# A change to a kernel

A Trainium2 kernel in raw Bass. Each change is traced through the code before it is run; then its result is given, and at the end why.

## The inputs

From the reference program:

~~~python
D_MODEL = 1024
BATCH = 1
SEQ = 256
DEPTH = 1
PLE_DIM = 256
MIX_WIDTH = D_MODEL
HG_WIDTH = D_MODEL // 2
HG_HEADS = 4
HG_DK = HG_WIDTH // HG_HEADS
HG_DV = HG_WIDTH // HG_HEADS
HG_CHUNK = 64
SB_WIDTH = MIX_WIDTH - HG_WIDTH
SB_HEADS = 8
SB_DH = SB_WIDTH // SB_HEADS
SB_BLOCK = 128
D_FF = -(-8 * D_MODEL // (3 * 256)) * 256
IN_COLS = 4 * HG_WIDTH + 3 * SB_WIDTH
EPS = 1e-6
D_MIX = D_MODEL
D_LRU = D_MIX // 2
LRU_HEADS = 8
LRU_HEAD_DIM = D_LRU // LRU_HEADS
CONV_WIDTH = 4
LRU_C = 8.0
D_GLA = D_MIX - D_LRU
GLA_HEADS = 4
GLA_DV = D_GLA // GLA_HEADS
GLA_DK = GLA_DV // 2
GLA_GATE_RANK = 16
GLA_GATE_NORM = 16.0
GLA_CHUNK = 64
N_GROUPS = 4
EXPERTS_PER_GROUP = 8
N_EXPERTS = N_GROUPS * EXPERTS_PER_GROUP
TOP_K = 2
D_EXPERT = D_MODEL // 2
MOE_BLOCK = 256
D_IN_PROJ = 2 * D_LRU + 2 * GLA_HEADS * GLA_DK + 2 * D_GLA + GLA_GATE_RANK
_drawn_inputs = setup_inputs
def setup_inputs(seed=0):
    out = dict(first_inputs(seed))
    for name, value in second_inputs(seed + 1).items():
        if name != "x":
            out[name + "_2"] = value
    return out
def setup_inputs(seed=0):
    import zlib
    import numpy as np
    out = dict(_drawn_inputs(seed))
    spreads = {}
    factors = {'conv_b_2': 3.393,
     'lru_br_2': 23.312,
     'lru_bi_2': 7.56,
     'gla_ba_2': 8.0,
     'b_coarse_2': 28.581,
     'b_fine_2': 8.0}
    for name, (base, spread) in spreads.items():
        noise = np.random.default_rng([zlib.crc32(name.encode()), seed]).standard_normal(out[name].shape)
        drawn = base * np.exp(spread * noise) if base else spread * noise
        out[name] = __import__('jax').numpy.asarray(drawn.astype(out[name].dtype))
    for name, factor in factors.items():
        out[name] = (out[name] * factor).astype(out[name].dtype)
    return out
~~~

## The kernel

This version passes the check below. Parts that the changes do not touch are left out, as marked.

~~~python
from contextlib import ExitStack
import concourse.bass as bass
from concourse import mybir
F32 = mybir.dt.float32
F32R = mybir.dt.float32r
I32 = mybir.dt.int32
U32 = mybir.dt.uint32
ALU = mybir.AluOpType
ACT = mybir.ActivationFunctionType
AX = mybir.AxisListType
P = 128
EPS = 1e-6
# ... lines 13 to 15 left out
def build_program(nc, d, out):
    T, D = d["x"].shape[1:]
    KT = D // P
    TT = T // P
    D_FF = d["w_down"].shape[1]
# ... lines 21 to 23 left out
    HW = d["hg_out_norm"].shape[1]
# ... lines 25 to 44 left out
    CH = 2048
    assert (T, D, DE, NE) == (256, 1024, 512, 32) and HW == 512
    ctx = ExitStack()
    with ctx:
        def sb(name, shape, dt=F32):
            return ctx.enter_context(nc.sbuf_tensor(name, shape, dt))
# ... lines 51 to 85 left out
        for engine, steps in (
                ("act_a", (("gain_ready", 1), ("x_hi", 8), ("hT_ready", 4), ("vec_ready", 2), ("pT_ready", 1), ("lb_ready", 2),
                           ("csig_ready", 1), ("hg_sig", 4), ("vtok_ready", 4),
                           ("half_kept", 2 * (levels - 1)), ("a_ready", 8),
                           ("pp_out", 4))),
# ... lines 91 to 97 stand in the diff
                           ("sx_ready", 8), ("hg_mul", 2), ("mix_out", 4),
                           ("h1_ready", 4), ("r_sq", 1), ("yss", 1), ("h2_ready", 4),
                           ("h3_ready", 4))),
                ("dve_b", (("gs_ready", 1), ("lam_v", 3), ("conv0", 8), ("gs2_ready", 1), ("conv1", 8), ("ls_ready", 1),
# ... lines 102 to 108 stand in the diff
                ("pool_a", (("lv_zero", 1),)),
                ("pe_a", (("gT_done", 1), ("xT_done", 4), ("vT_done", 1), ("pT_done", 1), ("vtok_done", 4), ("z_done", 8),
# ... lines 111 to 121 left out
        def sem(name):
            name, _ = shared.get(name, (name, 0))
            if name not in sems:
                sems[name] = ctx.enter_context(nc.semaphore(name))
            return sems[name]
# ... lines 127 to 141 left out
        hT = sb("hT", [P, KT * T])
        mixin = sb("mixin", [P, KT * T])
# ... lines 144 to 146 left out
        SV4 = sb("SV4", [P, TT * HW])
# ... lines 148 to 152 left out
        xk = R24[:, 2 * KT * T:3 * KT * T]
# ... lines 154 to 157 left out
        ones = sb("ones", [P, T])
# ... lines 159 to 186 left out
        bank = [ctx.enter_context(nc.psum_tensor(f"bank{i}", [P, 512], F32)) for i in range(4)]
        acc = ctx.enter_context(nc.psum_tensor("acc", [P, 4, 512], F32))
        bank += [acc[:, i, :] for i in range(4)]
        def tile(region, k, n=1):
            return region[:, k * T:(k + n) * T]
        def half(region, k, t):
            return region[:, k * T + t * P:k * T + (t + 1) * P]
# ... lines 194 to 204 left out
        def upto(name, value=1):
            _, before = shared.get(name, (name, 0))
            return sem(name), value + before
        def signal_free(e, engine):
            for name in FREE[engine]:
                e.drain().then_inc(sem(name), 1)
# ... lines 211 to 218 left out
        HALF = CH // 2
# ... lines 220 to 265 left out
        def act_dense(act, layer, dst, func=ACT.Copy):
# ... lines 267 to 282 left out
        def act_source(act, name, src, at, ready):
            for b in range(4):
                ready(b)
                act.activation(tile(R24_r[:, at[0]:at[0] + KT * T], 2 * b, 2), tile(src, 2 * b, 2),
                               ACT.Copy).then_inc(sem(f"{name}_src_hi"), 1)
        def dve_source(dve, name, src, at):
            for b in range(4):
                dve.wait_ge(*upto(f"{name}_src_hi", b + 1))
                dve.tensor_tensor(tile(R24_r[:, at[1]:at[1] + KT * T], 2 * b, 2),
                                  tile(src, 2 * b, 2),
                                  tile(R24_r[:, at[0]:at[0] + KT * T], 2 * b, 2).bitcast(F32),
                                  ALU.subtract).then_inc(sem(f"{name}_src_lo"), 1)
# ... lines 295 to 321 left out
        def act_square(act, name, b, src, dst):
            act.activation(tile(dst, 2 * b, 2), src, ACT.Square).then_inc(sem(f"{name}_sq"), 1)
        def act_root(act, name, src, width):
            act.wait_ge(*upto(f"{name}_ss"))
            act.activation(rms_of(name), src, ACT.Sqrt, bias=epsc[:, :],
                           scale=1.0 / width).then_inc(sem(f"{name}_rms"), 1)
# ... lines 328 to 342 left out
        def dve_rinv(dve, name):
            dve.wait_ge(*upto(f"{name}_rms"))
            dve.reciprocal(rms_of(name), rms_of(name)).then_inc(sem(f"{name}_rinv"), 1)
# ... lines 346 to 356 left out
        og_rms, og_scale = rms[:, 0:T], acc[:, :, 0:T]
# ... lines 358 to 360 left out
        er = [SV4[:, 0:512], SV4[:, 512:1024]]
# ... lines 362 to 365 left out
        lsx = SV4
# ... lines 367 to 375 left out
        lru = sb("lru", [P, 4 * HT])
# ... lines 377 to 382 stand in the diff
        rt = V4
        rs = vrow[:, 96:P]
# ... lines 385 to 389 left out
        iotc = brow[:, TT * NE:TT * NL]
        xsT = [xs_low[:, 0:5 * SLOTS + WIN], xs_high[:, 0:3 * SLOTS + WIN]]
        xs_view = [bass.AP(x.tensor, x.offset, [list(x.ap[0]), [SLOTS, n], [1, SLOTS + WIN]])
                   for x, n in zip(xsT, (5, KT - 5))]
# ... lines 394 to 400 stand in the diff
        within = pT[:, 0:NWIN]
# ... lines 402 to 409 left out
        slot_ix, past = SV4[:, 384:384 + NO * NWIN], SV4[:, 384 + NO * NWIN:384 + 2 * NO * NWIN]
# ... lines 411 to 417 left out
        hidT, yb = SV4[:, 0:P], SV4[:, P:P + 256]
# ... lines 419 to 440 left out
        NF = D_FF // 256
        ada_w = d["w_ada_2"][0].rearrange("(k p) n -> p k n", p=P)
        ADA_B = 6 * D // CH
# ... lines 444 to 447 left out
        ADA_REST = [(b, k) for k in range(KT) for b in range(1, ADA_B)]
# ... lines 449 to 458 left out
        def _(sp):
# ... lines 460 to 482 left out
            def ada_rest(m):
                b, k = ADA_REST[m]
                if m >= 2:
# ... lines 486 to 519 stand in the diff
                         ).then_inc(sem("pproj_full"), 16)
            sp.wait_ge(*upto("wout1_lo0", 4))
            sp.wait_ge(*upto("wout1_lo1", 4))
            sp_dense(sp, pgate)
            sp.wait_ge(*upto("gate_lo", NF))
            sp.wait_ge(*upto("up_lo", NF))
            sp.wait_ge(*upto("bd_zero", 2))
            for dst, w in ((wrb, "lru_wr_2"), (wib, "lru_wi_2")):
                wv = d[w][0].rearrange("(n two) i j -> two i n j", two=2)
                for r in range(2):
                    sp.dma_start(dst[r * 64:(r + 1) * 64, :].rearrange("p (n j) -> p n j", j=P)
# ... lines 531 to 556 left out
            sp.dma_start(wv[:, :, 0:NG], d["w_coarse_2"][0].rearrange("(k p) n -> p k n", p=P)
                          ).then_inc(sem("rw_in"), 16)
            sp.dma_start(wv[:, :, NG:NL], d["w_fine_2"][0].rearrange("(k p) n -> p k n", p=P)
                          ).then_inc(sem("rw_in"), 16)
            sp.dma_start(bcf[:, 0:NG], d["b_coarse_2"]).then_inc(sem("rw_in"), 16)
            sp.dma_start(bcf[:, NG:NL], d["b_fine_2"]).then_inc(sem("rw_in"), 16)
# ... lines 563 to 585 left out
            sp.wait_ge(*upto("og_rows"))
# ... lines 587 to 592 stand in the diff
            sp.wait_ge(*upto("tbl_ready"))
            def expert(i, par):
# ... lines 595 to 616 left out
        def _(pool):
            pool.memset(ones[:, :], 1.0).then_inc(sem("ones_set"), 1)
# ... lines 619 to 628 left out
                               ).then_inc(sem("ident_set"), 1)
# ... lines 630 to 721 left out
            pool.wait_ge(*upto("rw_in", 16 * 4))
# ... lines 723 to 725 left out
            for dst, per_tile in ((wg, gs[:, KT:2 * KT]), (cm, modT[:, 3 * KT:4 * KT])):
                pool.tensor_tensor(dst.rearrange("p (k n) -> p k n", k=KT),
                                   wcf[:, 0:KT * NL].rearrange("p (k n) -> p k n", k=KT),
                                   per_tile.unsqueeze(2).to_broadcast([P, KT, NL]), ALU.mult
                                   ).then_inc(sem("router"), 1)
# ... lines 731 to 736 left out
            pool.wait_ge(*upto("mix2_ready", 3))
# ... lines 738 to 748 stand in the diff
                                          min_val=0, max_val=NWIN)
                with pool.If(windows > 0):
# ... lines 751 to 754 left out
                    def gather(w, first=False):
# ... lines 756 to 758 left out
                        if first:
# ... lines 760 to 774 left out
        def _(act):
# ... lines 776 to 786 left out
            act.activation(vec[:, 0:KT], bank[4][:, 0:KT], ACT.Copy).then_inc(sem("gain_ready"), 1)
            act.wait_ge(*upto("gain_ready"))
            for k in range(KT):
                act.wait_ge(*upto("xT_done", k // 2 + 1))
                act.activation(tile(R24_r, k), bank[XT_BANKS[k // 2]][:, (k % 2) * T:(k % 2 + 1) * T],
                               ACT.Copy, scale=v("attn_pre_norm", k)).then_inc(sem("x_hi"), 1)
# ... lines 793 to 803 left out
            act.activation(vec[:, KT:NV], bank[4][:, P + KT:P + NV], ACT.Copy).then_inc(sem("vec_ready"), 1)
# ... lines 805 to 807 left out
            act.activation(rms_of("n1"), bank[7][:, 0:T], ACT.Sqrt, bias=epsc[:, :],
                           scale=1.0 / D).then_inc(sem("n1_rms"), 1)
# ... lines 810 to 815 left out
            act.activation(pT[:, :], bank[5][:, :], ACT.Copy).then_inc(sem("pT_ready"), 1)
# ... lines 817 to 839 left out
            def soft(n):
                step, part = n // 2, slice(n % 2 * 1536, n % 2 * 1536 + 1536)
                if step == 0:
                    act.wait_ge(*upto("z_out", SB_HEADS))
                    act.activation(lb_[:, part], zb[:, part], ACT.Abs).then_inc(sem("sp"), 1)
# ... lines 845 to 850 left out
                                       ).then_inc(sem("sp"), 1)
# ... lines 852 to 857 left out
                                       ).then_inc(sem("sp"), 1)
# ... lines 859 to 880 left out
            act.activation(mod_row(0), bank[ADA_BANK[0]][:, :], ACT.Copy).then_inc(sem("ada_row"), 1)
# ... lines 882 to 893 left out
            for b in range(2):
                act.wait_ge(*upto("osb_done", b + 1))
                for m in range(2):
                    k = 2 * b + m
                    act.activation(tile(R24_r, HT + k), bank[2 + b][:, m * T:(m + 1) * T], ACT.Copy,
                                   scale=v("sb_out_norm", k)).then_inc(sem("wout1_src_hi"), 1)
# ... lines 900 to 905 left out
            act.activation(slot_r[6], slot[0], ACT.Copy).then_inc(sem("gate_hi"), 1)
            act.wait_ge(*upto("up_full", 16))
            act.activation(slot_r[8], slot[1], ACT.Copy).then_inc(sem("up_hi"), 1)
# ... lines 909 to 919 left out
            for b in range(4):
                act.wait_ge(*upto("h1_ready", b + 1))
                for k in range(2 * b, 2 * b + 2):
                    act.activation(tile(R24_r[:, SRC_HI[0]:SRC_HI[0] + KT * T], k), tile(hT, k), ACT.Copy,
                                   scale=v("ffn_pre_norm", k)).then_inc(sem("ffn_src_hi"), 1)
                act_square(act, "nffn", b, tile(hT, 2 * b, 2), uT)
            act_root(act, "nffn", bank[7][:, 0:T], D)
            def ffn_parts(i, last):
                act.wait_ge(*upto("gate_done", i + 1))
                if not last:
                    act.wait_ge(*upto("gate_full", i * 16 + 32))
                    act.activation(slot_r[6], slot[0], ACT.Copy).then_inc(sem("gate_hi"), 1)
# ... lines 932 to 935 left out
                act.activation(slot_r[10], slot[4], ACT.Copy).then_inc(sem("down_hi"), 1)
                act.wait_ge(*upto("hid_ready", i + 1))
                act.activation(T4_r[:, 0:512], S4[:, 512:1024], ACT.Copy).then_inc(sem("hid_hi"), 1)
                if not last:
                    act.wait_ge(*upto("up_full", i * 16 + 32))
                    act.wait_ge(*upto("up_done", i + 1))
                    act.activation(slot_r[8], slot[1], ACT.Copy).then_inc(sem("up_hi"), 1)
# ... lines 943 to 952 left out
            act.activation(rms_of("nfpost"), rms_of("nfpost"), ACT.Sqrt, bias=epsc[:, :],
                           scale=1.0 / D).then_inc(sem("nfpost_rms"), 1)
# ... lines 955 to 987 left out
            for b in range(1, ADA_B):
                act.wait_ge(*upto("ada_summed", b))
                act.activation(mod_row(b), bank[ADA_BANK[b]][:, :], ACT.Copy).then_inc(sem("ada_row"), 1)
# ... lines 991 to 1005 left out
            act.activation(glr[:, :], bank[4][0:GATE_RANK, 0:T], ACT.Copy).then_inc(sem("glr_out"), 1)
# ... lines 1007 to 1021 left out
            act.activation(e2[0], b64, ACT.Exp, scale=IG).then_inc(sem("ge_ready"), 1)
            act.activation(e2[1], b64, ACT.Exp, scale=-IG).then_inc(sem("ge_ready"), 1)
            for n in range(2):
                act.wait_ge(*upto("gd_ready", 2 * n + 2))
                act.activation(er[n], er[n], ACT.Exp, scale=IG).then_inc(sem("ge_ready"), 1)
# ... lines 1027 to 1036 left out
            act.activation(th, T4[:, :], ACT.Tanh, scale=-1.0).then_inc(sem("lru_th"), 1)
# ... lines 1038 to 1047 left out
            for b in range(2):
                act.wait_ge(*upto("gelu_in", b + 1))
                act.activation(tile(gel, 2 * b, 2), tile(gel, 2 * b, 2), ACT.Tanh,
                               scale=SQRT_2_OVER_PI).then_inc(sem("gelu_tanh"), 1)
            for b in range(2):
# ... lines 1053 to 1055 left out
                act.activation(tile(XC, 2 * b, 2), bank[2 + b][:, :], ACT.Copy).then_inc(sem("og_out"), 1)
# ... lines 1057 to 1063 left out
            act.activation(og_rms, bank[6][:, T:2 * T], ACT.Sqrt, bias=epsc[:, :], scale=1.0 / P
                           ).then_inc(sem("og_rms"), 1)
# ... lines 1066 to 1068 left out
            def wout2_hi(b):
                act.wait_ge(*upto("mix2_ready", max(1, b)))
                act.activation(tile(R24_r, 2 * b, 2), tile(mixin, 2 * b, 2), ACT.Copy
# ... lines 1072 to 1081 left out
            for b in range(4):
                act.wait_ge(*upto("x2_ready", 2 * b + 2))
                act_square(act, "nffn2", b, tile(hT, 2 * b, 2), xk)
            act.wait_ge(*upto("nffn2_ss"))
            act.activation(rs[:, 18:18 + TT], bank[0][:, 64:64 + TT], ACT.Sqrt, bias=epsc[:, :],
                           scale=1.0 / D).then_inc(sem("nffn2_rms"), 1)
# ... lines 1088 to 1097 stand in the diff
            act.activation(rs[:, 8:8 + TT], rs[:, 8:8 + TT], ACT.Exp).then_inc(sem("e21_ready"), 1)
            act.wait_ge(*upto("gt2_rows"))
            act.activation(gt2band, bank[2][:, 0:256], ACT.Copy).then_inc(sem("gt2_band"), 1)
            act.wait_ge(*upto("slots_set"))
            for n, at in enumerate((12, 13, 7, 8)):
                for t in range(TT):
                    act.activation(slot_diag[n * TT + t], ident[:, :],
                                   ACT.Copy, scale=rs[:, at * TT + t:at * TT + t + 1]
                                   ).then_inc(sem("slot_diag"), 1)
            act.wait_ge(*upto("mx_ready", 3))
            for k in range(KT):
                act.wait_ge(*upto("xs_done", k + 1))
                act.activation(xs_tile(k), bank[k % 2][:, :], ACT.Identity, scale=gain_x[:, k:k + 1],
                               bias=shift_x[:, k:k + 1]).then_inc(sem("xs_out"), 1)
            act.wait_ge(*upto("tbl_ready"))
            def expert(i, par):
                windows = act.value_load(tbl[0:1, bass.ds(i * NBUF + (NW_AT + par), 1)],
                                         min_val=0, max_val=NWIN)
                with act.If(windows > 0):
                    before = act.value_load(tbl[0:1, bass.ds(i * NBUF + (WB_AT + par), 1)],
                                            min_val=0, max_val=MAXWIN)
                    def window(now):
# ... lines 1120 to 1123 left out
                        act.activation(
                            hidT.rearrange("p (c s) -> p c s", c=2),
                            bank[2][:, 0:T].rearrange("p (c s) -> p c s", c=2)
                            [:, :, 2 * WIN:P], ACT.Copy).then_inc(sem("ht_out"), 1)
                        act.wait_ge(*upto("y_scaled", now))
                        act.activation(yp_hi, yb, ACT.Copy).then_inc(sem("yp_hi"), 1)
# ... lines 1130 to 1140 left out
            for t in range(TT):
                act.activation(scrap[:, t * D:(t + 1) * D].rearrange("p (g n) -> p g n", g=4),
                               acc[:, :, t * 256:(t + 1) * 256], ACT.Square,
                               accum_out=rs[:, 20 + t:21 + t]).then_inc(sem("fin_ss"), 1)
            act.wait_ge(*upto("fin_ss", TT))
            act.activation(rs[:, 22:22 + TT], rs[:, 20:20 + TT], ACT.Sqrt, bias=epsc[:, :],
                           scale=1.0 / D).then_inc(sem("fin_rms"), 1)
        @block.tensor
        def _(pe):
# ... lines 1150 to 1320 left out
            def down(i, first, last):
                pe.wait_ge(*upto("down_lo", i + 1))
                pe.wait_ge(*upto("hid_lo", i + 1))
                for k in range(2):
                    x_hi, x_lo = T4_r[:, k * T:(k + 1) * T], T4_r[:, 512 + k * T:512 + (k + 1) * T]
                    for m in range(KT):
                        o = bank[2 + m // 2][:, (m % 2) * T:(m % 2 + 1) * T]
                        c = slice(k * D + m * P, k * D + (m + 1) * P)
                        pe.matmul(o, slot_r[10][:, c], x_hi,
                                  start=(first and k == 0 and m % 2 == 0), stop=False,
                                  skip_group_check=True)
                        pe.matmul(o, slot_r[10][:, c], x_lo, start=False, stop=False,
                                  skip_group_check=True)
# ... lines 1334 to 1349 left out
            pe.drain().then_inc(sem("y_done"), 1)
# ... lines 1351 to 1353 left out
            pe.wait_ge(*upto("hid_ready", NF))
# ... lines 1355 to 1366 left out
            pe.wait_ge(*upto("ada_mac", len(ADA_REST)))
            pe.wait_ge(*upto("pgate_out1", 2))
            for b in range(1, ADA_B):
                for j in range(4):
                    mm = pe.matmul(bank[ADA_BANK[b]][32 * j:32 * j + 32, :], ones[:, 0:32],
                                   ada_sum[b][:, j * 512:(j + 1) * 512], start=True, stop=True,
                                   skip_group_check=True)
# ... lines 1374 to 1457 left out
            for h in range(GLA_HEADS):
                mm = pe.matmul(og_scale[:, h, :], pick[h * 32:(h + 1) * 32, :],
                               og_rms[h * 32:(h + 1) * 32, :], start=True, stop=True)
            mm.then_inc(sem("og_rows"), 1)
            def wout2_half(j, ks):
                w_hi, w_lo = (slot_r[n] for n in wout2[4][2 * j:2 * j + 2])
                for t in range(2):
                    for k in ks:
                        if t == 0:
                            pe.wait_ge(*upto("wout2_src_lo", k // 2 + 1))
                        c = slice(k * 256 + t * P, k * 256 + (t + 1) * P)
                        o = bank[2 + j][:, t * T:(t + 1) * T]
                        lo_k = tile(T4_r, k) if k < HT else tile(R24_r, KT + k)
                        pe.matmul(o, w_hi[:, c], tile(R24_r, k), start=(k == 0 and t == 0), stop=False,
                                  skip_group_check=True)
                        pe.matmul(o, w_hi[:, c], lo_k, start=False, stop=False, skip_group_check=True)
                        mm = pe.matmul(o, w_lo[:, c], tile(R24_r, k), start=False, stop=(k == KT - 1),
                                       skip_group_check=True)
                return mm
            for j in range(2):
                pe.wait_ge(*upto(f"wout2_lo{j}", 2))
# ... lines 1479 to 1488 stand in the diff
                pe.wait_ge(*upto("x2_ready", 2 * b + 2))
                for k in range(2 * b, 2 * b + 2):
                    for t in range(TT):
                        mm = pe.matmul(bank[t][:, 0:NL], half(hT, k, t), wg[:, k * NL:(k + 1) * NL],
                                       start=(k == 0), stop=(k == KT - 1), skip_group_check=True)
                return mm
            def token_sums(b):
                for k in range(2 * b, 2 * b + 2):
                    for t in range(TT):
                        mm = pe.matmul(acc[:, b, t * T + (k % 2) * P:t * T + (k % 2 + 1) * P],
                                       half(hT, k, t), ident[:, :],
# ... lines 1500 to 1528 stand in the diff
                               ones[:, 0:WIN], gt2_diag[:, k * P:(k + 1) * P], start=True, stop=True)
# ... lines 1530 to 1532 left out
            pe.matmul(bank[1][0:NE, 3 * NE:3 * NE + 1], A0, ones[:, 0:1], start=True, stop=False)
            pe.matmul(bank[1][0:NE, 3 * NE:3 * NE + 1], A1, ones[:, 0:1], start=False, stop=True)
            pe.matmul(bank[1][:, 0:NE], tri_lt[:, :], A0, start=True, stop=True)
            pe.matmul(bank[1][:, NE:2 * NE], ones[:, 0:P], A0, start=True, stop=False)
            pe.matmul(bank[1][:, NE:2 * NE], tri_lt[:, :], A1, start=False, stop=True)
            pe.matmul(bank[1][:, 2 * NE:3 * NE], ones[:, 0:P], A0, start=True, stop=False)
# ... lines 1539 to 1554 stand in the diff
                    pe.matmul(bank[2][0:NE, 0:3], tri_lt[0:NE, 0:NE], counts3, start=True, stop=True
                              ).then_inc(sem("before_done"), 1)
                if k == 6:
                    pe.wait_ge(*upto("perm_set", 2))
                    pe.matmul(bank[3][:, 0:NV5 * NO + 1], ones[0:NE, 0:P], permv, start=True, stop=True
# ... lines 1560 to 1567 left out
            for n in range(4 * TT):
                mm = pe.matmul(bank[2 + n // 4][:, (n % 4) * P:(n % 4 + 1) * P], ones[:, 0:P],
                               slot_diag[n], start=True, stop=True)
            mm.then_inc(sem("slot_rows"), 1)
            def combine(last=False):
                for t in range(TT):
                    for part in (yp_hi, yp_lo):
                        for g in range(P // WIN):
                            band = slice(g * WIN, (g + 1) * WIN)
                            mm = pe.matmul(bank[4 + g][:, t * 256:(t + 1) * 256],
                                           oh[band, t * P:(t + 1) * P], part[band, :], start=False,
                                           stop=last and t == TT - 1 and part is yp_lo,
                                           skip_group_check=True)
# ... lines 1581 to 1633 left out
        def _(dve):
            signal_free(dve, "dve")
            dve.wait_ge(*upto("gain_ready"))
            for k in range(KT):
                dve.wait_ge(*upto("x_hi", k // 2 * 2 + 2))
                dve.scalar_tensor_tensor(
# ... lines 1640 to 1642 left out
                    op0=ALU.mult, op1=ALU.subtract).then_inc(sem("x_lo"), 1)
# ... lines 1644 to 1646 left out
            dve.tensor_tensor(small[:, 0:4], vec[:, g:g + HT], vec[:, g + HT:g + 2 * HT],
                              ALU.subtract).then_inc(sem("lbd_ready"), 1)
            dve.wait_ge(*upto("n1_rms"))
            dve.reciprocal(rms_of("n1"), rms_of("n1")).then_inc(sem("n1_rinv"), 1)
# ... lines 1651 to 1783 left out
            for b in range(2):
                dve.wait_ge(*upto("wout1_src_hi", 4 + 2 * b))
                for m in range(2):
                    k = 2 * b + m
                    dve.scalar_tensor_tensor(
                        out=tile(R24_r[:, KT * T:2 * KT * T], HT + k), in0=bank[2 + b][:, m * T:(m + 1) * T],
                        scalar=v("sb_out_norm", k), in1=tile(R24_r, HT + k).bitcast(F32),
                        op0=ALU.mult, op1=ALU.subtract).then_inc(sem("wout1_src_lo"), 1)
# ... lines 1792 to 1837 left out
            def ffn_source(b):
                for k in range(2 * b, 2 * b + 2):
                    dve.wait_ge(*upto("ffn_src_hi", k + 1))
                    dve.scalar_tensor_tensor(out=tile(src_lo, k), in0=tile(hT, k),
                                             scalar=v("ffn_pre_norm", k), in1=tile(src_hi, k).bitcast(F32),
                                             op0=ALU.mult, op1=ALU.subtract).then_inc(sem("ffn_src_lo"), 1)
# ... lines 1844 to 1849 left out
            def ada_mac(m, a, z):
                b, k = ADA_REST[m]
                raw, total, c = ada_raw[m % 2][:, a:z], ada_sum[b][:, a:z], csil[:, k:k + 1]
                dve.wait_ge(*upto(f"ada_raw{m % 2}", 16 * (m // 2 + 1)))
                if k == 0:
                    ins = dve.tensor_scalar(total, raw, c, None, ALU.mult)
                else:
                    dve.wait_ge(*upto("ada_mac", m - 1))
                    ins = dve.scalar_tensor_tensor(out=total, in0=raw, scalar=c, in1=total,
                                                   op0=ALU.mult, op1=ALU.add)
                if z == CH:
                    ins.then_inc(sem("ada_mac"), 1)
            def ffn_parts(i, last):
                dve.wait_ge(*upto("gate_done", i + 1))
# ... lines 1864 to 1876 stand in the diff
                dve.tensor_tensor(S4[:, 512:1024], S4[:, 0:512], bank[1][:, :], ALU.mult
# ... lines 1878 to 1892 left out
            dve.tensor_tensor(lru[:, HT:2 * HT], lru[:, HT:2 * HT], lru[:, 0:HT], ALU.subtract
# ... lines 1894 to 1949 left out
            def proj2_source(b):
                for k in range(2 * b, 2 * b + 2):
                    dve.wait_ge(*upto("proj2_src_hi", k + 1))
                    dve.scalar_tensor_tensor(out=tile(src_lo, k), in0=tile(uT, k), scalar=modT[:, k:k + 1],
                                             in1=tile(src_hi, k).bitcast(F32), op0=ALU.add,
                                             op1=ALU.subtract).then_inc(sem("proj2_src_lo"), 1)
# ... lines 1956 to 1979 left out
            dve.scalar_tensor_tensor(out=ls, in0=ls, scalar=0.0, in1=lsx[:, 512:1024], op0=ALU.min,
                                     op1=ALU.subtract).then_inc(sem("ls_ready"), 1)
# ... lines 1982 to 2072 left out
            dve.wait_ge(*upto("og_rms"))
            dve.reciprocal(og_rms, og_rms).then_inc(sem("og_rinv"), 1)
            dve_lo(dve, wout2, 0, 1)
            def wout2_lo(b):
                dst = tile(T4_r, 2 * b, 2) if b < 2 else tile(R24_r, KT + 2 * b, 2)
                dve.wait_ge(*upto("wout2_src_hi", b + 1))
                dve.tensor_tensor(dst, tile(mixin, 2 * b, 2), tile(R24_r, 2 * b, 2).bitcast(F32),
                                  ALU.subtract).then_inc(sem("wout2_src_lo"), 1)
# ... lines 2081 to 2100 left out
            dve.tensor_tensor(shift_x, shift_x, mx[:, 2 * KT:3 * KT], ALU.add).then_inc(sem("mx_ready"), 1)
            dve.tensor_tensor(gain_x, gain_x, mx[:, 3 * KT:4 * KT], ALU.add).then_inc(sem("mx_ready"), 1)
            dve.wait_ge(*upto("mx_ready", 2))
            dve.scalar_tensor_tensor(out=gain_x, in0=gain_x, scalar=1.0, in1=mx[:, 4 * KT:5 * KT],
                                     op0=ALU.add, op1=ALU.mult).then_inc(sem("mx_ready"), 1)
            def x2(c):
                i, j = divmod(c, 2)
                dve.wait_ge(*upto(f"wout2_done{j}", i + 1))
                for m in range(2):
                    k = 2 * c + m
                    dve.scalar_tensor_tensor(out=tile(hT, k), in0=bank[2 + j][:, m * T:(m + 1) * T],
# ... lines 2112 to 2125 stand in the diff
                steps[0] += 1
                dve.wait_ge(*upto("route", steps[0]))
            def tab(at, n=NE):
                return rt[:, at:at + TT * n].rearrange("p (t n) -> p t n", t=TT)
            def val(i):
                return rs[:, i * TT:(i + 1) * TT]
            def over(i, n):
                return val(i).unsqueeze(2).to_broadcast([P, TT, n])
# ... lines 2134 to 2139 left out
            dve.reciprocal(val(9), val(9)).then_inc(sem("nffn2_rinv"), 1)
            dve.wait_ge(*upto("nffn2_rinv"))
            dve.wait_ge(*upto("crow_out"))
            for t in range(TT):
                dve.scalar_tensor_tensor(out=lgv[:, t, :], in0=bank[t][:, 0:NL], scalar=rs[:, 18 + t:19 + t],
                                         in1=crow, op0=ALU.mult, op1=ALU.add).then_inc(sem("lg_out"), 1)
            dve.wait_ge(*upto("lg_out", TT))
# ... lines 2147 to 2150 left out
            def first_of(eq, iota, dst, n, i, same=ALU.is_equal):
                step(dve.scalar_tensor_tensor(out=eq, in0=eq, scalar=-1000.0, in1=iota,
                                              op0=ALU.mult, op1=ALU.add))
                step(dve.tensor_reduce(val(i), eq, AX.X, ALU.min))
                step(dve.tensor_tensor(dst, eq, over(i, n), same))
            first_of(tab(64, NG), ic, tab(128, NG), NG, 1, ALU.not_equal)
            others = tab(128, NG).unsqueeze(3).to_broadcast([P, TT, NG, EPG])
            step(dve.scalar_tensor_tensor(
                out=tab(192).rearrange("p t (g e) -> p t g e", e=EPG), in0=others, scalar=NEG_BIG,
                in1=lgv[:, :, NG:NL].rearrange("p t (g e) -> p t g e", e=EPG),
                op0=ALU.mult, op1=ALU.add))
            step(dve.tensor_reduce(val(5), tab(192), AX.X, ALU.max))
            step(dve.tensor_tensor(tab(256), tab(192), over(5, NE), ALU.is_equal))
            first_of(tab(256), ie, tab(TA1), NE, 1)
            step(dve.scalar_tensor_tensor(out=tab(192), in0=tab(TA1), scalar=2 * NEG_BIG,
                                          in1=tab(192), op0=ALU.mult, op1=ALU.add))
            step(dve.tensor_reduce(val(6), tab(192), AX.X, ALU.max))
            step(dve.tensor_tensor(tab(256), tab(192), over(6, NE), ALU.is_equal))
            first_of(tab(256), ie, tab(TA2), NE, 1)
            dve.tensor_tensor(tab(TA), tab(TA1), tab(TA2), ALU.add).then_inc(sem("a_set"), 1)
            dve.tensor_tensor(val(4), val(6), val(5), ALU.subtract).then_inc(sem("dm_ready"), 1)
# ... lines 2172 to 2177 stand in the diff
            dve.wait_ge(*upto("base_zero"))
            dve.tensor_copy(evals[:, 2:3], bank[1][0:NE, 3 * NE:3 * NE + 1]).then_inc(sem("counts_in"), 1)
            step(dve.tensor_tensor(
                tab(320), bank[1][:, 0:2 * NE].rearrange("p (t n) -> p t n", t=TT),
                base[:, 0:NE].unsqueeze(1).to_broadcast([P, TT, NE]), ALU.add))
# ... lines 2183 to 2188 stand in the diff
                dve.scalar_tensor_tensor(out=Psel_r[:, t, :], in0=iot[:, :], scalar=s2,
                                         in1=Psel_r[:, t, :].bitcast(F32), op0=ALU.is_equal, op1=ALU.add
# ... lines 2191 to 2197 left out
            step(dve.tensor_tensor(permv[:, 0:NWIN], count.to_broadcast([NE, NWIN]),
                                   iot[0:NE, 0:T:WIN], ALU.is_gt))
            step(dve.tensor_reduce(evals[:, 3:4], permv[:, 0:NWIN], AX.X, ALU.add))
            dve.tensor_tensor(counts3[:, 2:3], evals[:, 3:4], kept, ALU.max
# ... lines 2202 to 2213 stand in the diff
            dve.tensor_copy(evals[:, 4:5], bank[2][0:NE, 2:3]).then_inc(sem("evals_set"), 1)
            step(dve.scalar_tensor_tensor(out=ordkey, in0=counts3[:, 1:2], scalar=-1000.0,
                                          in1=bank[2][0:NE, 1:2], op0=ALU.mult, op1=ALU.add))
            step(dve.tensor_scalar(perm, iot[0:NE, 0:NO], 1000.0, ordkey, ALU.subtract, ALU.is_equal))
# ... lines 2218 to 2230 left out
            step(dve.tensor_tensor(past.rearrange("p (e w) -> p e w", w=NWIN), inside, by_rank(COUNT),
# ... lines 2232 to 2289 left out
            dve.reciprocal(rs[:, 22:22 + TT], rs[:, 22:22 + TT]).then_inc(sem("fin_rinv"), 1)
# ... lines 2291 to 2319 left out
~~~

## The check

Each version is built for the chip and then run in the instruction-level simulator with its race detector on. The run must end, and the outputs must be finite and agree with the reference within bounds. A version can fail by a data race, a semaphore race, a deadlock, NaN or inf, wrong values, a read of memory that it has not written, or a refusal by the build. The simulator fills memory that was never written with NaN and refuses most reads of bytes that still belong to an earlier tile.

## Change 1, to the kernel above

~~~diff
--- before.py
+++ after.py
@@ -91,7 +91,7 @@
                 ("act_b", (("lam", 3), ("glr_out", 1), ("ga", 5), ("ge_ready", 4),
                            ("lgate_out", 8), ("lru_a", 1), ("lru_th", 1), ("gv_out", 2),
                            ("lru_root", 1), ("gelu_tanh", 2), ("og_out", 2), ("og_sq", 2),
-                           ("og_rms", 1), ("h2tok", 4), ("ec_ready", 1),
+                           ("og_rms", 1), ("h2tok", 2), ("ec_ready", 1),
                            ("e21_ready", 1), ("xs_out", 8))),
                 ("dve_a", (("x_lo", 8), ("lbd_ready", 1), ("csil_ready", 1), ("crep_ready", 8), ("f_ready", 4),
                            ("q_ready", 1), ("k_ready", 4), ("hgate_ready", 4), ("z_out", 8),
@@ -102,7 +102,7 @@
                            ("b64_ready", 8), ("b256_ready", 2), ("la_ready", 4), ("gi_ready", 1),
                            ("a2_ready", 1), ("lru_m", 1), ("u_ready", 1), ("lru_h", 4),
                            ("gelu_y", 2), ("og_rinv", 1), ("og_part", 2),
-                           ("mx_ready", 3), ("base_zero", 1), ("x2_ready", 8), ("lg_out", 2),
+                           ("mx_ready", 3), ("base_zero", 1), ("cm_sum", 1), ("x2_ready", 8), ("lg_out", 2),
                            ("cs_ready", 1), ("a_set", 1), ("dm_ready", 1), ("counts_in", 1),
                            ("psel_ready", 2), ("counts_set", 3), ("evals_set", 3),
                            ("perm_set", 2))),
@@ -377,6 +377,7 @@
         NL = NG + NE
         lg = vrow[:, 0:TT * NL]
         wg, cm = SV4[:, 0:KT * NL], SV4[:, 512:512 + KT * NL]
+        cm_sum = SV4[:, 320:320 + NL]
         crow, base = V4[:, 960:960 + NL], V4[:, 900:900 + NE + 1]
         mx = sb("mx", [P, 5 * KT])
         shift_x, gain_x = mx[:, 0:KT], mx[:, KT:2 * KT]
@@ -394,7 +395,6 @@
         def xs_tile(k):
             return xsT[k // 5][:, (k % 5) * SLOTS:(k % 5 + 1) * SLOTS]
         h2_hi, h2_lo = R24_r[:, 0:KT * T], R24_r[:, KT * T:2 * KT * T]
-        h2_tok = mixin
         Psel_r = T4_r[:, :].rearrange("p (t s) -> p t s", t=TT)
         y_out, scrap = mixin, Whi[:, 0:2 * D]
         slotrow = G4
@@ -486,34 +486,41 @@
                     sp.wait_ge(*upto("ada_mac", m - 1))
                 sp.dma_start(ada_raw[m % 2], ada_w[:, k, b * CH:(b + 1) * CH]
                              ).then_inc(sem(f"ada_raw{m % 2}"), 16)
-            def ffn_load_in(i, first):
-                if not first:
+            def ffn_load_gate(i):
+                if i:
                     sp.wait_ge(*upto("gate_lo", i))
                 sp.dma_start(slot[0].rearrange("p (k n) -> p k n", k=KT),
                              ffn_g[:, :, bass.ds(i * 256, 256)]).then_inc(sem("gate_full"), 16)
-                if not first:
+            def ffn_load_up(i):
+                if i:
                     sp.wait_ge(*upto("up_lo", i))
                 sp.dma_start(slot[1].rearrange("p (k n) -> p k n", k=KT),
                              ffn_g[:, :, bass.ds(i * 256 + D_FF, 256)]).then_inc(sem("up_full"), 16)
-            def ffn_load_out(i, first):
-                if not first:
+            def ffn_load_down(i):
+                if i:
                     sp.wait_ge(*upto("down_lo", i))
                 sp.dma_start(slot[4].rearrange("p (k n) -> p k n", k=2),
                              ffn_d[:, bass.ds(i * 2, 2), :]).then_inc(sem("down_full"), 16)
-            ffn_load_in(0, True)
+            ffn_load_gate(0)
+            ffn_load_up(0)
             sp_rest(sp, wout1)
             sp.wait_ge(*upto("wout1_done0", 2))
             sp.wait_ge(*upto("wout1_done1", 2))
-            ffn_load_out(0, True)
+            ffn_load_down(0)
+            ffn_load_gate(1)
+            ffn_load_up(1)
             ada_rest(0)
             ada_rest(1)
-            for i in range(1, NF):
-                ffn_load_in(i, False)
-                if 2 * i < len(ADA_REST):
+            for i in range(NF - 1):
+                if 2 <= 2 * i < len(ADA_REST):
                     ada_rest(2 * i)
-                ffn_load_out(i, False)
-                if 2 * i < len(ADA_REST):
+                if i + 2 < NF:
+                    ffn_load_gate(i + 2)
+                if 2 <= 2 * i < len(ADA_REST):
                     ada_rest(2 * i + 1)
+                ffn_load_down(i + 1)
+                if i + 2 < NF:
+                    ffn_load_up(i + 2)
             sp.wait_ge(*upto("ada_mac", len(ADA_REST)))
             sp.dma_start(slot[5].rearrange("p (k n) -> p k n", k=PLE // P),
                          d["ple_proj"][0].rearrange("(k p) n -> p k n", p=P)
@@ -587,6 +594,7 @@
             sp.dma_start(gfin[:, :], d["g_final_2"].partition_broadcast(P)
                          ).then_inc(sem("gfin_in"), 16)
             sp.wait_ge(*upto("nffn2_ss"))
+            sp.wait_ge(*upto("xtok_done", 4))
             expert_part("wg", 2, 2)
             sp.wait_ge(*upto("xs_done", KT))
             expert_part("wd", 2, 2)
@@ -738,11 +746,6 @@
             pool.memset(xsT[0][:, 5 * SLOTS:5 * SLOTS + WIN], 0.0).then_inc(sem("pad_zero"), 1)
             pool.memset(xsT[1][:, 3 * SLOTS:3 * SLOTS + WIN], 0.0).then_inc(sem("pad_zero"), 1)
             pool.wait_ge(*upto("pad_zero", 2))
-            for t in range(TT):
-                c = slice(t * D, (t + 1) * D)
-                pool.wait_ge(*upto("h2tok", 2 * t + 2))
-                pool.tensor_tensor(h2_lo[:, c], h2_tok[:, c], h2_hi[:, c].bitcast(F32), ALU.subtract
-                                   ).then_inc(sem("h2lo"), 1)
             pool.wait_ge(*upto("tbl_ready"))
             def expert(i, par):
                 windows = pool.value_load(tbl[0:1, bass.ds(i * NBUF + (NW_AT + par), 1)],
@@ -1088,10 +1091,9 @@
             act.wait_ge(*upto("nffn2_rinv"))
             act.wait_ge(*upto("xtok_done", 4))
             for t in range(TT):
-                for dst in (h2_hi, h2_tok):
-                    act.activation(dst[:, t * D:(t + 1) * D].rearrange("p (g n) -> p g n", g=4),
-                                   acc[:, :, t * T:(t + 1) * T], ACT.Copy, scale=rs[:, 18 + t:19 + t]
-                                   ).then_inc(sem("h2tok"), 1)
+                act.activation(h2_hi[:, t * D:(t + 1) * D].rearrange("p (g n) -> p g n", g=4),
+                               acc[:, :, t * T:(t + 1) * T], ACT.Copy, scale=rs[:, 18 + t:19 + t]
+                               ).then_inc(sem("h2tok"), 1)
             act.wait_ge(*upto("cs_ready"))
             act.activation(rt[:, 0:TT * NG], rt[:, 0:TT * NG], ACT.Exp).then_inc(sem("ec_ready"), 1)
             act.wait_ge(*upto("dm_ready"))
@@ -1479,10 +1481,9 @@
                 wout2_half(j, range(HT))
             for j in range(2):
                 wout2_half(j, range(HT, KT)).then_inc(sem(f"wout2_done{j}"), 1)
-            pe.wait_ge(*upto("router", 2))
-            for k in range(KT):
-                pe.matmul(bank[1][:, 64:64 + NL], ones[:, 0:P], cm[:, k * NL:(k + 1) * NL],
-                          start=(k == 0), stop=False)
+            pe.wait_ge(*upto("cm_sum"))
+            pe.wait_ge(*upto("rw_in", 16 * 4))
+            pe.matmul(bank[1][:, 64:64 + NL], ones[:, 0:P], cm_sum, start=True, stop=False)
             pe.matmul(bank[1][:, 64:64 + NL], ones[0:1, 0:P], bcf[:, :], start=False, stop=True
                       ).then_inc(sem("crow_done"), 1)
             def logits(b):
@@ -1500,29 +1501,24 @@
                                        start=(k % 2 == 0 and t == 0), stop=True,
                                        skip_group_check=True)
                 mm.then_inc(sem("xtok_done"), 1)
-            def mean_square(b):
-                pe.wait_ge(*upto("nffn2_sq", b + 1))
-                for k in range(2 * b, 2 * b + 2):
-                    for t in range(TT):
-                        mm = pe.matmul(bank[0][:, 64 + t:65 + t], half(xk, k, t), ones[:, 0:1],
-                                       start=False, stop=(k == KT - 1), skip_group_check=True)
-                return mm
             pe.wait_ge(*upto("wout2_lo0", 4))
             pe.wait_ge(*upto("x2_ready", 2))
             wout2_half(0, range(KT)).then_inc(sem("wout2_done0"), 1)
-            pe.wait_ge(*upto("crow_out"))
-            for b in range(2):
-                logits(b)
-                token_sums(b)
-                mean_square(b)
             pe.wait_ge(*upto("wout2_lo1", 4))
             wout2_half(1, range(KT)).then_inc(sem("wout2_done1"), 1)
-            logits(2)
-            token_sums(2)
-            mean_square(2)
+            pe.wait_ge(*upto("crow_out"))
+            pe.wait_ge(*upto("router", 1))
+            for b in range(3):
+                logits(b)
             logits(3).then_inc(sem("lg_done"), 1)
-            token_sums(3)
-            mean_square(3).then_inc(sem("nffn2_ss"), 1)
+            pe.wait_ge(*upto("sq_sum", 4))
+            for m in range(2):
+                for t in range(TT):
+                    mm = pe.matmul(bank[0][:, 64 + t:65 + t], half(xk, m, t), ones[:, 0:1],
+                                   start=False, stop=(m == 1), skip_group_check=True)
+            mm.then_inc(sem("nffn2_ss"), 1)
+            for b in range(4):
+                token_sums(b)
             pe.wait_ge(*upto("gt2_diag"))
             for k in range(KT):
                 mm = pe.matmul(bank[2][(k // 2) * WIN:(k // 2 + 1) * WIN, (k % 2) * P:(k % 2 + 1) * P],
@@ -1539,16 +1535,17 @@
             pe.matmul(bank[1][:, 2 * NE:3 * NE], ones[:, 0:P], A1, start=False, stop=True
                       ).then_inc(sem("rank_done"), 1)
             pe.wait_ge(*upto("gt2_band"))
-            pe.wait_ge(*upto("h2lo", TT))
             def gather(k, t):
                 c = slice(t * D + k, (t + 1) * D, KT)
                 pe.matmul(bank[k % 2][:, :], h2_hi[:, c], Psel_r[:, t, :], start=(t == 0), stop=False)
                 return pe.matmul(bank[k % 2][:, :], h2_lo[:, c], Psel_r[:, t, :], start=False,
                                  stop=(t == TT - 1))
             pe.wait_ge(*upto("psel_ready", 1))
+            pe.wait_ge(*upto("h2lo", 1))
             gather(0, 0)
             gather(1, 0)
             pe.wait_ge(*upto("psel_ready", TT))
+            pe.wait_ge(*upto("h2lo", TT))
             for k in range(KT):
                 if k == 3:
                     pe.wait_ge(*upto("counts_set", 3))
@@ -1864,13 +1861,14 @@
                 dve.wait_ge(*upto("hid_ready", i))
                 dve.tensor_tensor(per_token(S4[:, 0:512]), per_token(bank[0][:, :]), rinv_of("nffn"),
                                   ALU.mult).then_inc(sem("gate_scaled"), 1)
-                if 2 * i < len(ADA_REST):
-                    ada_mac(2 * i, 0, CH)
-                    ada_mac(2 * i + 1, 0, HALF)
+                m = 2 * (i - 1)
+                if 0 <= m < len(ADA_REST):
+                    ada_mac(m, 0, CH)
+                    ada_mac(m + 1, 0, HALF)
                 if not last:
                     lo(slot[0], slot_r[6], slot_r[7], "gate", i + 2)
-                if 2 * i < len(ADA_REST):
-                    ada_mac(2 * i + 1, HALF, CH)
+                if 0 <= m < len(ADA_REST):
+                    ada_mac(m + 1, HALF, CH)
                 lo(slot[4], slot_r[10], slot_r[11], "down", i + 1)
                 dve.wait_ge(*upto("silu_ready", i + 1))
                 dve.wait_ge(*upto("up_done", i + 1))
@@ -2112,14 +2110,29 @@
                                              scalar=modT[:, 2 * KT + k:2 * KT + k + 1], in1=tile(hT, k),
                                              op0=ALU.mult, op1=ALU.add).then_inc(sem("x2_ready"), 1)
             dve.memset(base[:, 0:1], 0.0).then_inc(sem("base_zero"), 1)
+            dve.wait_ge(*upto("router", 2))
+            dve.tensor_reduce(cm_sum, cm.rearrange("p (k n) -> p n k", k=KT), AX.X, ALU.add
+                              ).then_inc(sem("cm_sum"), 1)
+            def sq_sum(b):
+                dve.wait_ge(*upto("nffn2_sq", b + 1))
+                if b == 0:
+                    return
+                if b > 1:
+                    dve.wait_ge(*upto("sq_sum", b))
+                dve.tensor_tensor(tile(xk, 0, 2), tile(xk, 0, 2), tile(xk, 2 * b, 2), ALU.add
+                                  ).then_inc(sem("sq_sum"), 2 if b == 1 else 1)
             x2(0)
             dve_lo(dve, wout2, 1, 0)
             x2(1)
             dve.wait_ge(*upto("crow_done"))
             dve.tensor_copy(crow, bank[1][:, 64:64 + NL]).then_inc(sem("crow_out"), 1)
             dve_lo(dve, wout2, 1, 1)
+            sq_sum(0)
+            sq_sum(1)
             x2(2)
+            sq_sum(2)
             x2(3)
+            sq_sum(3)
             steps = [0]
             def step(ins):
                 ins.then_inc(sem("route"), 1)
@@ -2172,6 +2185,18 @@
             dve.wait_ge(*upto("ec_ready"))
             step(dve.tensor_reduce(val(2), tab(0, NG), AX.X, ALU.add))
             step(dve.reciprocal(val(2), val(2)))
+            for t in range(TT):
+                c = slice(t * D, (t + 1) * D)
+                dve.wait_ge(*upto("h2tok", t + 1))
+                dve.scalar_tensor_tensor(out=h2_lo[:, c].rearrange("p (g n) -> p g n", g=4),
+                                         in0=acc[:, :, t * T:(t + 1) * T], scalar=rs[:, 18 + t:19 + t],
+                                         in1=h2_hi[:, c].bitcast(F32).rearrange("p (g n) -> p g n", g=4),
+                                         op0=ALU.mult, op1=ALU.subtract).then_inc(sem("h2lo"), 1)
+            dve.wait_ge(*upto("e21_ready"))
+            step(dve.tensor_scalar(val(7), val(4), 1.0, None, ALU.add))
+            step(dve.reciprocal(val(7), val(7)))
+            step(dve.tensor_tensor(val(7), val(7), val(2), ALU.mult))
+            step(dve.tensor_tensor(val(8), val(7), val(4), ALU.mult))
             dve.wait_ge(*upto("rank_done"))
             step(dve.tensor_tensor_scan(base[:, 1:NE + 1], ones[:, 0:NE], bank[1][:, 2 * NE:3 * NE], 0.0,
                                         ALU.mult, ALU.add))
@@ -2183,6 +2208,7 @@
             for c, ta in enumerate((TA1, TA2)):
                 step(dve.tensor_tensor(tab(ta), tab(ta), tab(320), ALU.mult))
                 step(dve.tensor_reduce(val(12 + c), tab(ta), AX.X, ALU.add))
+            dve.drain().then_inc(sem("slots_set"), 1)
             for t in range(TT):
                 s1, s2 = (rs[:, (12 + c) * TT + t:(12 + c) * TT + t + 1] for c in range(2))
                 step(dve.tensor_scalar(Psel_r[:, t, :], iot[:, :], s1, None, ALU.is_equal))
@@ -2202,12 +2228,6 @@
                               ).then_inc(sem("counts_set"), 1)
             dve.wait_ge(*upto("counts_set", 3))
             dve.tensor_copy(evals[:, 3:4], counts3[:, 2:3]).then_inc(sem("evals_set"), 1)
-            dve.wait_ge(*upto("e21_ready"))
-            step(dve.tensor_scalar(val(7), val(4), 1.0, None, ALU.add))
-            step(dve.reciprocal(val(7), val(7)))
-            step(dve.tensor_tensor(val(7), val(7), val(2), ALU.mult))
-            step(dve.tensor_tensor(val(8), val(7), val(4), ALU.mult))
-            dve.drain().then_inc(sem("slots_set"), 1)
             dve.memset(hidw[0:2 * WIN, :], 0.0)
             dve.wait_ge(*upto("before_done"))
             dve.tensor_copy(evals[:, 1:2], bank[2][0:NE, 0:1]).then_inc(sem("evals_set"), 1)
~~~

### Trace

1. The diff, in order.
 - `act_b`: `h2tok` 4→2. `dve_b`: `cm_sum` 1 inserted before `x2_ready`.
 - New region `cm_sum = SV4[:, 320:356]` (NL = 4+32 = 36). `h2_tok` alias of `mixin` removed.
 - SP FFN loads are split and prefetched further ahead: `gate_full`, `up_full`, `down_full`, `ada_raw`.
 - SP: an added `xtok_done` 4 wait before `expert_part("wg", 2, 2)`.
 - Pool: the h2lo subtraction removed.
 - ACT: writes only `h2_hi`, one `h2tok` per t.
 - PE: the crow matmul contracts `cm_sum`; `mean_square` is replaced by two tiles after `sq_sum` 4; logits and token sums reordered; `h2lo` waits moved.
 - DVE: ada work shifted one trip; `cm_sum`, `sq_sum`, `h2lo` added; `val(7)`/`val(8)` and `slots_set` moved earlier.

2. Shared counters. `upto` adds the preceding totals, so counts must match the increments. ACT now gives two `h2tok` increments, TT = 2, matching 2. In `dve_b` the code order is the `base_zero` memset, then the `cm_sum` reduce, then `x2(0)`: the list's order. `psel_ready`, `counts_in` and `counts_set` keep their order.

3. FFN loads. NF = 2816/256 = 11; ADA_REST has 2·8 = 16 entries. SP prologue: gate 0, up 0, wout1, down 0, gate 1 (waits `gate_lo` 1), up 1 (`up_lo` 1), ada 0, ada 1.
 - Trip 0: gate 2 waits `gate_lo` 2, down 1 waits `down_lo` 1, up 2 waits `up_lo` 2. DVE part 0 does no ada (m = -2), calls `lo` for gate 2 and down 1, and ACT's `up_full` 32 is met by up 1.
 - Trip 1: ada 2 waits `ada_mac` 1, given by DVE part 1 with m = 0; gate 3 waits `gate_lo` 3, given next; ada 3 waits `ada_mac` 2, given by the second half; then down 2 and up 3.
 - Trip 7: ada 14 waits 13 and ada 15 waits 14; part 7 performs macs 12 and 13, giving both.
 - Trip 9: only down 10. Part 8 performs macs 14 and 15; the final wait for 16 is met.
 Could SP and DVE block each other? Part i consumes down i, loaded in trip i-1, and gate i+1, loaded in trip i-1. No cycle. Each reload follows the corresponding `_lo`, so one load per slot is outstanding and `gate_full` counts stay unambiguous.

4. `cm_sum`. Its columns 320:356 avoid `wg` 0:288, `cm` 512:800 and `slot_ix` from 384. DVE waits `router` 2 before reducing `cm`; "p (k n) -> p n k" reduced on X sums over k, so one ones-matmul equals the former eight. PE waits `cm_sum`, and `rw_in` 64 for `bcf`. The `wg` reads get `router` 1. Pool's own waits before writing the neighbouring columns are left out. The later `yb` (128:384) is expert work, after crow.

5. Second `wout2_half(1)` overwrites bank 3, which `x2(1)` reads. Formerly `logits(1)` supplied `x2_ready` 4 first; is that order lost? PE waits `wout2_lo1` 4, and the last of those increments comes from `dve_lo(dve, wout2, 1, 1)`, issued on DVE after `x2(1)` and after `crow_out`. The Trainium skill calls DVE strict FIFO, so bank 3 has been read. Bank 2 is covered by `x2_ready` 2.

6. `sq_sum`. Trip b=0 only waits; b=1 waits `nffn2_sq` 2, adds tiles 2,3 into 0,1 and increments by 2; b=2 waits for 2 and gives 3; b=3 waits for 3 and gives 4. PE waits 4. Does ACT reach the squares? Square b waits `x2_ready` 2b+2, and `x2(b)` precedes `sq_sum(b)` on DVE. At b=1 both `x2(0)` and `x2(1)` are done. An increment of 2 on a compute engine is unusual: the skill's overview gives compute semaphores increments of 1. No printed line shows a builder check refusing 2, so this remains a small doubt.

7. Mean-square flags. `logits(0)` at k=0 uses `start=True` on bank 0, clearing its bits, as the skill's PSUM page states for the whole bank. Columns 64,65 are first written with m=0, `start=False`: overwrite. m=1 accumulates. Even and odd k sums together give all eight tiles. ACT reads after `nffn2_ss`; DVE's logits read needs `nffn2_rinv`, hence is later than those writes and that ACT read. Bank 1's `crow` was copied before `crow_out`, which PE awaits before logits.

8. `nffn2_ss` now precedes the token sums, so a user of it as "hT finished" would be early. The printed SP load received `xtok_done` 4; ACT's h2 loop already waits it.

9. `h2lo` on DVE reads `acc` (banks 4-7), the same banks ACT reads. `h2tok` 1 alone would let ACT's t=1 read overlap DVE's t=0 read, and the PSUM page counts two reads as a collision. However DVE first passes `dve.wait_ge(*upto("ec_ready"))`, and ACT issues that Exp after both `h2tok` activations. Both ACT reads are complete, so the overlap cannot occur.

10. `h2lo` operands: in0 is PSUM [P,4,256], in1 the same shape in SBUF, one PSUM input only, fp32r output to SBUF; legal for VectorE. `h2_lo` shares tiles with the wout2 low source; PE finished those matmuls before `xtok_done`. The value is acc·rinv − h2_hi, as before. PE waits `h2lo` 1 before the t=0 gathers and TT before the rest; `h2_hi` is covered through DVE's `h2tok` wait. Combine's later writes to banks 4-7 follow `h2lo` TT in PE order.

11. Moved `val(7)`/`val(8)`: `val(2)` and `e21_ready` precede them, and no printed line rewrites rs columns 14:18 before ACT's use. `slots_set` drains after `val(12)`, `val(13)`. ACT may thus write `slot_diag` earlier; its location is left out, but `rank_done` and the tab reads precede. Does DVE stall? `e21` needs `dm_ready`, already given; PE's rank needs `a_set`, already given. No cycle.

12. Pool loses only its `h2tok` waits and goes to `tbl_ready`; `mixin` loses a writer and the pool reader together. PE's `h2lo` count is still 2.

13. Weighing: no certain fault found. The riskiest access is DVE's read of `acc` beside ACT, closed by `upto("ec_ready")`; next, bank 3's reuse, closed by `wout2_lo1` 4. Residual doubt lies in the increment of 2 and unseen placements. The forecast is a pass.

Verdict before the run: it passes the check (chance of passing: 82 in 100).

### Result

The version passed the check. It also gave the right result on a Trainium2 chip.

## Why change 1 passed

A near version failed with a data race:

~~~text
RaceCondition: Single-core race (core 0)
WRITE(w3_gate_52) without proper synchronization with prior op READ(hT) which is PE instruction #3708, but this WRITE is only synchronized with PE instructions through #3707. The current op is SDMA packets on HWDGE queue of SP (qSPDynamicHW) engines 0,1,2,3,4,5,6,7,8,9,10,11,12,13,14,15 (#128 on engine 0).
Prior Instruction I-4070 :  PE Matmult out=[dt.float32@acc_set:[[2048, 128], [1, 128]]] in=[dt.float32@ident_set:[[128, 128], [1, 128]], dt.float32@hT_set:[[2048, 128], [1, 128]]] start_tensor_calc=True stop_tensor_calc=True tile_size=(128, 128) tile_position=(0, 0) 
[cut]
~~~

From that version to this one:

~~~diff
--- before.py
+++ after.py
@@ -595,4 +595,5 @@
                          ).then_inc(sem("gfin_in"), 16)
             sp.wait_ge(*upto("nffn2_ss"))
+            sp.wait_ge(*upto("xtok_done", 4))
             expert_part("wg", 2, 2)
             sp.wait_ge(*upto("xs_done", KT))
~~~

The place where the near version breaks is hT's last reads. In the kernel before the change, `mean_square(3).then_inc(sem("nffn2_ss"), 1)` followed `token_sums(3)` on PE, so SP's `sp.wait_ge(*upto("nffn2_ss"))` also meant that the token sums had finished reading hT. Change 1 raises `nffn2_ss` on the last reduced mean-square matmul and only then runs `token_sums(b)` for four values of b, each reading `half(hT, k, t)`. The old wait no longer covers those reads.

The near version lacks only `sp.wait_ge(*upto("xtok_done", 4))`. Its message names the pair: an SP HWDGE write of `w3_gate_52` against PE #3708 reading hT, with the write ordered only through #3707. Instruction I-4070 has `acc_set` as output and `ident_set` and `hT_set` as inputs, the shape of a token-sum matmul. That #3707 is the matmul raising `nffn2_ss` is likely; the message does not say so. That the write of `w3_gate_52` lands on hT's bytes comes from the message; that `expert_part("wg", 2, 2)` issues it is inferred from the place of the added wait, since its body is left out.

`xtok_done` rises once per `token_sums`, so 4 means all four ended. The Trainium skill's TensorE page says matmuls complete in program order, so the last increment covers the earlier reads. The message shows the deciding rule: an overwrite by a DMA on SP's queue must be synchronized with every earlier PE read of the same bytes.

The trace in hindsight. The forecast was right. Step 8 decided it: `nffn2_ss` now precedes the token sums, and the SP load gained `xtok_done` 4. It left the overlap with hT conditional, which the message supplies. Step 5 rests on the left-out body of `dve_lo` for the `wout2_lo1` count, step 11 on the unprinted place of `slot_diag`, and step 4 leaves Pool's own waits open. The passing runs settle step 6's doubt: an increment of 2 on `sq_sum` is accepted by the build and runs on the chip. The simulator found no conflict from the earlier `slot_diag` writes. The two reads of `acc` in step 9 stay ordered by `ec_ready`; no run of a version without that wait is shown.

To carry over. When a reordering moves a semaphore's increment ahead of other work on the same engine, check each waiter for reads that it covered only because they came earlier in that engine's order. Here the load over hT needed its own wait on the token sums.
